# A change to a kernel

A Trainium2 kernel in raw Bass. Each change is traced through the code before it is run; then its result is given, and at the end why.

## The inputs

From the reference program:

~~~python
D_MODEL = 1024
BATCH = 1
SEQ = 256
DEPTH = 2
CHUNK = 64
NORM_EPS = 1e-6
ROPE_BASE = 10000.0
RET_HEADS = 4
RET_DK = 128
RET_DV = 128
RET_QK_W = RET_HEADS * RET_DK
RET_W = RET_HEADS * RET_DV
RET_GN_EPS = 1e-5
RWKV_HEAD = 64
RWKV_HEADS = 8
RWKV_W = RWKV_HEADS * RWKV_HEAD
RWKV_DECAY_LORA = 64
RWKV_AAA_LORA = 64
RWKV_GATE_LORA = 160
RWKV_GN_EPS = 64e-5
RWKV_SPLITS = (RWKV_W, 2 * RWKV_W, 3 * RWKV_W, 3 * RWKV_W + RWKV_DECAY_LORA, 3 * RWKV_W + RWKV_DECAY_LORA + RWKV_AAA_LORA)
RWKV_COLS = 3 * RWKV_W + RWKV_DECAY_LORA + RWKV_AAA_LORA + RWKV_GATE_LORA
MLA_HEADS = 8
MLA_Q_LORA = 256
MLA_KV_LORA = 128
MLA_NOPE = 64
MLA_ROPE = 32
MLA_V = 64
MLA_W = MLA_HEADS * MLA_V
Q_BLOCK = 128
N_BRANCH = 3
BRANCH_W = 512
IN_SIZES = (RET_QK_W, RET_QK_W, RET_W, RET_W, RWKV_COLS, MLA_Q_LORA, MLA_KV_LORA + MLA_ROPE, N_BRANCH * D_MODEL)
IN_SPLITS = tuple(np.cumsum(IN_SIZES)[:-1].tolist())
IN_COLS = sum(IN_SIZES)
D_FF = 2816
N_EXPERTS = 8
TOP_K = 2
~~~

The reference program's inputs, by name, type and shape:

~~~text
x: float32 [1, 256, 1024]
positions: int32 [1, 256]
attn_norm: float32 [2, 1024]
w_in: float32 [2, 1024, 7360]
rwkv_mu: float32 [2, 1824]
rwkv_w0: float32 [2, 512]
rwkv_w2: float32 [2, 64, 512]
rwkv_a0: float32 [2, 512]
rwkv_a2: float32 [2, 64, 512]
rwkv_g2: float32 [2, 160, 512]
rwkv_k_k: float32 [2, 512]
rwkv_k_a: float32 [2, 512]
rwkv_r_k: float32 [2, 8, 64]
rwkv_lnx_w: float32 [2, 512]
mla_q_norm: float32 [2, 256]
mla_w_qb: float32 [2, 256, 768]
mla_kv_norm: float32 [2, 128]
mla_w_kvb: float32 [2, 128, 1024]
w_branch: float32 [2, 3, 512, 1024]
w_o: float32 [2, 1024, 1024]
ffn_norm: float32 [2, 1024]
ffn_w_gate: float32 [1, 1024, 2816]
ffn_w_up: float32 [1, 1024, 2816]
ffn_w_down: float32 [1, 2816, 1024]
moe_router: float32 [1, 1024, 8]
moe_w_gate: float32 [1, 8, 1024, 3584]
moe_w_up: float32 [1, 8, 1024, 3584]
moe_w_down: float32 [1, 8, 3584, 1024]
final_norm: float32 [1024]
~~~

## The kernel

This version passes the check below. Parts that the changes do not touch are left out, as marked.

~~~python
import numpy as np
import concourse.bass as bass
from concourse import mybir
F32 = mybir.dt.float32
I32 = mybir.dt.int32
ALU = mybir.AluOpType
ACT = mybir.ActivationFunctionType
AX = mybir.AxisListType
P = 128
SEQ, D, DEPTH, CHUNK = 256, 1024, 2, 64
T = SEQ // P
KD = D // P
# ... lines 13 to 21 left out
RING = 3
# ... lines 23 to 25 left out
HALF = SLOT // 2
# ... lines 27 to 38 left out
CAP = (64, 96)
# ... lines 40 to 43 left out
def constants():
# ... lines 45 to 48 left out
    c["slots"] = np.tile(np.arange(1, max(CAP) + 1, dtype=np.float64), (P, 1))
# ... lines 50 to 135 left out
    for i in range(NH + 1):
        out += [(f"sM{i}", V)] if i < NH else [(f"kT0{hp}", A) for hp in range(4)]
        out += [(f"gt{2 + i // 8 * 2 + t}", A) for t in range(T if i in (3, NH) else 0)]
        out += [(f"oP{(i - 3) // 2}", A)] * (i > 2 and i % 2)
        out += [(f"pT{i - 1}", A)] * (i > 0)
    out += [("yT00", A), ("yT01", A)]
    for t in range(T):
        out += [(f"kT1{hp}", A) for hp in range(4)] * t
        out += [(f"M{t}{i}", V) for i in PAIRED] + [(f"br0{t}{t}", V)] + [("oP3", A)] * (t == 0)
        out += [(f"B{t}{u}", A) for u in range(len(SPREAD))]
        out += [("gt8", A), ("gt9", A), ("br210", V)] if t else [("gt6", A), ("gt7", A)]
        out += [(f"I{t}{g}", A) for g in range(2)]
        for lv in range(LEVELS):
            out += [(f"T{t}{lv}{g}", V) for g in range(2)]
            for g in range(2):
                out += [(f"X{t}{lv}{g}", V)] * (lv < LEVELS - 1) + [(f"XT{t}{lv}{g}", V)]
        out += [(("br001", "br201")[t], V), (f"Z{t}", A)] + [(f"W{t}{c}", A) for c in range(2)]
        out += [("yT10", A), ("dU20", V), ("dU21", V)] if t else []
        out += [(f"U{t}", A)]
        if t == 0:
            out += [("S1", V), ("br010", V), ("dU10", V), ("dU11", V), ("br200", V), ("S2", V)]
        else:
            out += [("S3", V), ("dU30", V), ("dU31", V), ("br211", V)]
        out += [(f"Y{t}{e}", A) for e in range(2)]
    out += [("gt10", A), ("br100", V), ("br110", V), ("yT11", V), ("gt11", A), ("br101", V), ("gT00", A), ("gT01", A)]
    out += [("br111", V), ("o00", V), ("gT10", A), ("gT11", A)]
    out += [(n, V) for n in ("o10", "o01", "fT00", "fT01", "o11")] + [("rp0", A)] * l + [("fT10", V), ("fT11", V)]
    if l == 0:
        for j in range(7):
            if j < 6:
                out += [(f"fg{j}{t}", A) for t in range(T)] + [(f"fu{j}{t}", V) for t in range(T)]
            if j > 0:
                out += [(f"hT{j - 1}{t}", V) for t in range(T)]
        out += [(f"fd{u}{t}", V) for t in range(T) for u in range(2)]
    else:
        out += [("router0", V), ("rp1", A), ("router1", V), ("rank0", V), ("rank1", V), ("count", V)]
    return [(f"{n}.{l}", e) for n, e in out]
JOBS = layer_jobs(0) + layer_jobs(1)
JOB_AT = {n: i for i, (n, _) in enumerate(JOBS)}
def place_jobs():
    bank_of, before, last = {}, {}, {b: -1 for b in range(BANKS)}
    for k, (name, _) in enumerate(JOBS):
        base, l = name.split(".")
        first, middle, final = (JOB_AT[f"{n}.{l}"] for n in ("mT00", "gt5", "gt11"))
        own = 4 if k <= middle else 2
        allowed = (5,) if base == "count" else range(5) if base in ("rank0", "rank1") else range(6) if name in ("o11.1", "fT10.1", "fT11.1", "rp0.1", "rp1.1", "router0.1", "router1.1") else range(BANKS - own, BANKS) if base in ("br001", "br201") or base.startswith("gt") else \
            range(BANKS - own) if first - 4 <= k <= final else range(BANKS)
        b = min(allowed, key=lambda i: last[i])
        bank_of[name], before[name] = b, last[b]
        last[b] = k
    return bank_of, before
BANK_OF, BEFORE = place_jobs()
PANELS = panels()
PAIRS = NE // 2
FURTHER = 6
ITEMS = NE + FURTHER
HALVES = 42
UNITS = 21
SLOTS = 10
KEPT = 9
STEADY = list(range(KEPT)) * 3 + [0, 2, 3, 4, 5, 6, 7, 1, 8, 2, 3, 4, 5, 6, 7]
ROUNDS = 4
STRAIGHT = 2
def round_end(r):
    return 8 * r + 8 if r < 3 else 28
def freed_count(k, eng):
    return sum(e == eng for _, e in JOBS[:k + 1])
def slot_tables():
    opening = [n if n < SLOTS else (n - SLOTS) % KEPT for n in range(2 * UNITS)]
# ... lines 205 to 210 stand in the diff
def slot_of(where, n):
    return TABLES[where][n]
def freed_by(where, n):
    table = TABLES[where]
    i = table[n]
    if i in table[:n]:
        return 2 * max(m for m in range(n) if table[m] == i) + 2
    earlier = TABLES[:where] if where == BETWEEN else ()
    return 2 * (max(m for m in range(2 * UNITS) if any(i == b[m] for b in (TABLES[BETWEEN], *earlier))) - 2 * UNITS) + 2
def loads_before(where, n):
    table = TABLES[where]
    i = table[n]
    if where == FIRST:
        return table[:n].count(i), 0
    return TABLES[FIRST].count(i) - TABLES[BETWEEN].count(i) + table[:n].count(i), TABLES[BETWEEN].count(i)
class Own:
    def __init__(self, eng, name, step_sem, freed_sem):
        self.eng, self.name, self.step_sem, self.freed_sem = eng, name, step_sem, freed_sem
        self.count, self.last = {}, None
    def step(self, ins, sem=None):
        sem = sem or self.step_sem
        self.count[id(sem)] = self.count.get(id(sem), 0) + 1
        ins.then_inc(sem, 1)
        self.last = (sem, self.count[id(sem)])
    def free(self, ins, job):
        self.step(ins, self.freed_sem)
        assert JOBS[JOB_AT[job]][1] == self.name
        assert self.count[id(self.freed_sem)] == freed_count(JOB_AT[job], self.name), job
    def settle(self):
        self.eng.wait_ge(*self.last)
class Signals:
    def __init__(self, nc):
        new = nc.alloc_semaphore
        self.ident_loaded = new("ident_loaded")
        self.const_loaded = new("const_loaded")
        self.pos_loaded = new("pos_loaded")
        self.mu_loaded = new("mu_loaded")
        self.vec_loaded = new("vec_loaded")
        self.early_loaded = [new(f"early{n}_loaded") for n in range(2)]
        self.o_half_loaded = new("o_half_loaded")
        self.gain_loaded = new("gain_loaded")
        self.router_loaded = new("router_loaded")
        self.fgain_loaded = new("fgain_loaded")
        self.i_hi_ready = new("i_hi_ready")
        self.i_lo_ready = new("i_lo_ready")
        self.i_half_used = new("i_half_used")
        self.i_x_hi_ready = new("i_x_hi_ready")
        self.i_x_lo_ready = new("i_x_lo_ready")
        self.f_hi_ready = new("f_hi_ready")
        self.f_lo_ready = new("f_lo_ready")
        self.f_half_used = new("f_half_used")
        self.f_x_hi_ready = new("f_x_hi_ready")
        self.f_x_lo_ready = new("f_x_lo_ready")
        self.vec_used = new("vec_used")
        self.k_hi_ready = new("k_hi_ready")
        self.k_lo_ready = new("k_lo_ready")
        self.vec_k_lo_ready = new("vec_k_lo_ready")
        self.k_x_hi_ready = new("k_x_hi_ready")
        self.k_x_lo_ready = new("k_x_lo_ready")
        self.last_y_hi_ready = new("last_y_hi_ready")
        self.m_lo_ready = new("m_lo_ready")
        self.gx_hi_ready = new("gx_hi_ready")
        self.gx_lo_ready = new("gx_lo_ready")
        self.act_g_hi_ready = new("act_g_hi_ready")
        self.pool_g_hi_ready = new("pool_g_hi_ready")
        self.g_lo_ready = new("g_lo_ready")
        self.g_used = new("g_used")
        self.product_ready = new("product_ready")
        self.freed_act = new("freed_act")
        self.freed_vec = new("freed_vec")
        self.act_step = new("act_step")
        self.vec_step = new("vec_step")
        self.pool_step = new("pool_step")
        self.out_stored = new("out_stored")
        self.angles_ready = new("angles_ready")
        self.trig_ready = new("trig_ready")
        self.sumsq_ready = new("sumsq_ready")
        self.var_ready = new("var_ready")
        self.root_ready = new("root_ready")
        self.factor_ready = new("factor_ready")
        self.shift_zero = new("shift_zero")
        self.xs_ready = new("xs_ready")
        self.lora_act_ready = new("lora_act_ready")
        self.knsq_ready = new("knsq_ready")
        self.knroot_ready = new("knroot_ready")
        self.decay_sig_ready = new("decay_sig_ready")
        self.rate_sig_ready = new("rate_sig_ready")
        self.logd_ready = new("logd_ready")
        self.exps_ready = new("exps_ready")
        self.cex_ready = new("cex_ready")
        self.scan_in_ready = new("scan_in_ready")
        self.rope_ready = new("rope_ready")
        self.gn_var_ready = new("gn_var_ready")
        self.gn_root_ready = new("gn_root_ready")
        self.ret_factor_ready = new("ret_factor_ready")
        self.ret_gate_ready = new("ret_gate_ready")
        self.ret_done = new("ret_done")
        self.qa_sumsq = new("qa_sumsq")
        self.qa_ready = new("qa_ready")
        self.mla_query_ready = new("mla_query_ready")
        self.mla_key_ready = new("mla_key_ready")
        self.masked_ready = new("masked_ready")
        self.prob_ready = new("prob_ready")
        self.scaled_ready = new("scaled_ready")
        self.merged_done = new("merged_done")
        self.blocks_ready = new("blocks_ready")
        self.x_ready = new("x_ready")
        self.state_ready = new("state_ready")
        self.rwkv_done = new("rwkv_done")
        self.y_pairs_done = new("y_pairs_done")
        self.route_exp = new("route_exp")
        self.route_diff = new("route_diff")
        self.mask_ready = new("mask_ready")
        self.items_ready = new("items_ready")
        self.sel_ready = new("sel_ready")
        self.early_sel_ready = new("early_sel_ready")
        self.pairs_ready = new("pairs_ready")
        self.low_half_loaded = {u: new(f"low_half{u}_loaded") for u in IN_HALVES}
        self.branch_half_used = new("branch_half_used")
        self.o_half_used = [new(f"o_half{j}_used") for j in range(2)]
        self.lnx_used = new("lnx_used")
        self.latent_added = new("latent_added")
        self.last_half_loaded = new("last_half_loaded")
        self.half_done = new("half_done")
        self.gathered = new("gathered")
        self.act_xg_ready = new("act_xg_ready")
        self.vec_xg_ready = new("vec_xg_ready")
        self.silu_ready = new("silu_ready")
        self.glu_ready = new("glu_ready")
        self.turned = new("turned")
        self.eht_ready = new("eht_ready")
        self.ey_ready = new("ey_ready")
        self.last_sel_ready = new("last_sel_ready")
        self.sel_turned = new("sel_turned")
        self.cur_ready = new("cur_ready")
        self.row_ready = new("row_ready")
        self.rows_ready = new("rows_ready")
# ... lines 348 to 353 stand in the diff
        self.vec_last_ready = new("vec_last_ready")
        self.scattered = new("scattered")
        self.h_added = new("h_added")
        self.half_sum_ready = new("half_sum_ready")
        self.fin_ready = new("fin_ready")
        self.router_wide = new("router_wide")
def build(nc, x, positions, all_gains, w_in, rwkv_mu, rwkv_w0, rwkv_w2, rwkv_a0, rwkv_a2, rwkv_g2, rwkv_k_k,
          rwkv_k_a, rwkv_r_k, rwkv_lnx_w, mla_w_qb, mla_w_kvb, w_branch, w_o,
          ffn_w_gate, ffn_w_up, ffn_w_down, moe_router, moe_units, final_norm, const, out):
    at = [-(-int(nc.sbuf_base) // 64) * 64]
    def sb(name, shape, dt=F32, where=None):
        size = -(-int(np.prod(shape[1:])) * 4 // 32) * 32
        if where is None:
            where = at[0]
            at[0] += size
        return nc.alloc_sbuf_tensor_at(name, shape, dt, offset=where)
    cst_at = at[0]
    cst = sb("cst", [P, CONST.shape[1]])
    gain_cols = sb("gain_cols", [P, GAIN_COLS])
    gains = gain_cols[:, 0:DEPTH * 2 * KD].rearrange("p (l g c) -> p l g c", l=DEPTH, g=2)
    mgain = gain_cols[:, DEPTH * 2 * KD:].rearrange("p (l c) -> p l c", l=DEPTH)
    cosT_at = at[0]
    cosT = sb("cosT", [P, T, 80])
    sinT = sb("sinT", [P, T, 80])
    stat = sb("stat", [P, 8, 16])
    den = sb("den", [P, NH, T])
    smax_at = at[0]
    smax = sb("smax", [P, NH, T])
    pos_i = sb("pos_i", [P, T], I32, where=smax_at)
    pos_f = sb("pos_f", [P, T], where=smax_at + 32)
    decay_end = sb("decay_end", [P, T, 4, 2])
    router = sb("router", [P, KD, NE])
    spare = sb("spare", [P, 1])
    even = 512
    at[0] = -(-at[0] // even) * even
    h = sb("h", [P, T, D])
    hnT_at = at[0]
    hnT = sb("hnT", [P, KD, SEQ])
    hn_at = at[0]
    hn = sb("hn", [P, T, D])
    y_ret = sb("y_ret", [P, T, W], where=hn_at)
    ring_at = at[0]
    ring = sb("ring", [P, RING, SLOT])
    ring_lo = sb("ring_lo", [P, RING, SLOT], F32R, where=ring_at)
    E = at[0] + -(at[0] + VEC_COLS * 4) % even
    at[0] = E
    vec = sb("vec", [P, VEC_COLS])
    pr_at = at[0]
    pr = sb("pr", [P, T, RWCOLS])
    scratch = at[0]
    prev = sb("prev", [P, T, RWCOLS])
    kk = sb("kk", [P, T, W], where=scratch)
    tmp = sb("tmp", [P, T, W], where=scratch + 4096)
    ab = sb("ab", [P, T, W], where=scratch + 8192)
    ld = sb("ld", [P, T, W])
    ec_at = at[0]
    ec = sb("ec", [P, T, W])
    enc = sb("enc", [P, T, W])
    gg = sb("gg", [P, T, W])
    y_rwkv = sb("y_rwkv", [P, T, W], where=hn_at)
    qa = sb("qa", [P, T, MLAC])
    B = at[0]
    assert pr_at % even == 0 and ec_at % even == 0 and B % (even // 2) == 0
    raw = sb("raw", [P, 4, T, W], where=B)
    qkT = sb("qkT", [P, 2, RH, T, P], where=B + 40960)
    rope_tmp = sb("rope_tmp", [P, 1024], where=B + 49152)
    ix_hi = sb("ix_hi", [P, KD, SEQ], F32R, where=ec_at - 4096)
    ix_lo = sb("ix_lo", [P, KD, SEQ], F32R, where=ec_at + 4096)
# ... lines 422 to 475 left out
    slots = [sb(f"slot{i}", [P, 2 * HALF], where=w) for i, w in enumerate(slot_at)]
    assert len(slots) == SLOTS and pr_at + 32768 <= ec_at and hn_at == hnT_at + 8192
# ... lines 478 to 499 left out
        where = small[0]
        small[0] += -(-int(np.prod(shape[1:])) * 4 // 32) * 32
        return sb(name, shape, dt, where=where)
# ... lines 503 to 541 left out
    unit_loaded = [nc.alloc_semaphore(f"unit{i}_loaded") for i in range(SLOTS)]
    slot_loaded = [nc.alloc_semaphore(f"slot{i}_loaded") for i in range(RING)]
# ... lines 544 to 565 left out
    def in_half(l, q, ring=ring):
        width = IN_PANELS[q // 2][1] * KD // 2
        return ring[:, (PANELS.index(("in", l, q // 2, 1))) % RING, width * (q % 2):width * (q % 2) + width], width
# ... lines 569 to 578 left out
    def g_quarter(l, n, ring=ring):
        return ring[:, PANELS.index(("gate", l, n // 4, 1)) % RING, QUARTER * (n % 4):QUARTER * (n % 4) + QUARTER]
# ... lines 581 to 585 left out
    def g_panel_loaded(eng, l, n):
        if n % 4 == 0:
            m = PANELS.index(("gate", l, n // 4, 1))
# ... lines 589 to 591 left out
    def k_quarter(l, n, ring=ring):
        m = PANELS.index((("branch", l, 1, 1), ("o", l, 1, 1))[n // 4])
# ... lines 594 to 629 left out
    def _(sp):
        sp.dma_start(cst[:, 0:P], const[:, 0:P]).then_inc(s.ident_loaded, 16)
        sp.dma_start(h[:, 0, :], x[0, 0:P, :]).then_inc(x_loaded[0], 16)
        def unit(e, j, u, where, part=slice(0, 2 * HALF), sem=None):
            i = slot_of(where, UNITS * j + u)
            src = moe_units[e, u:u + 1].rearrange("o q (p n) -> p (o q n)", p=P)
            sp.dma_start(slots[i][:, part], src[:, part]).then_inc(sem or unit_loaded[i], 16)
        low, high = slice(0, HALF), slice(HALF, 2 * HALF)
        def first_unit(u, part=slice(0, 2 * HALF)):
            unit(slice(0, 1), 0, u, FIRST, part, s.low_half_loaded[u] if part is low else None)
        for n, (kind, l, j, _) in enumerate(PANELS):
# ... lines 641 to 654 left out
            slot = ring[:, n % RING, :]
            sem = slot_loaded[n % RING]
            def cols(w, c0, width):
                k = w.shape[0] // P
                dst = slot[:, 0:k * width].rearrange("p (c n) -> p c n", c=k)
                sp.dma_start(dst, rows(w)[:, :, c0:c0 + width]).then_inc(sem, 16)
            if n < 2:
                c0, width = IN_PANELS[j]
                for part, loaded in ((slice(0, 4), s.early_loaded[n]), (slice(4, KD), sem)):
                    sp.dma_start(slot[:, part.start * width:part.stop * width].rearrange("p (c n) -> p c n", c=4),
                                 rows(w_in[l])[:, part, c0:c0 + width]).then_inc(loaded, 16)
                    if n == 0 and part.start == 0:
                        sp.dma_start(h[:, 1, :], x[0, P:2 * P, :]).then_inc(x_loaded[1], 16)
            elif kind == "in":
                cols(w_in[l], *IN_PANELS[j])
            elif kind == "gate":
                cols(w_in[l], C_GATE + D * BRANCHES[j // 2] + 512 * (j % 2), 512)
            elif kind == "lora":
                sp.dma_start(slot[0:64, 0:512], rwkv_w2[l]).then_inc(sem, 16)
                sp.dma_start(slot[64:128, 0:512], rwkv_a2[l]).then_inc(sem, 16)
                sp.dma_start(slot[:, 512:1024], rwkv_g2[l, 0:128, :]).then_inc(sem, 16)
                for t in range(T):
                    sp.dma_start(slot[32 * t:32 * t + 32, 1024:1536], rwkv_g2[l, 128:160, :]).then_inc(sem, 16)
            elif kind == "mla":
                sp.dma_start(slot[:, 0:1536].rearrange("p (c n) -> p c n", c=2), rows(mla_w_qb[l])).then_inc(sem, 16)
                sp.dma_start(slot[:, 1536:2560], mla_w_kvb[l]).then_inc(sem, 16)
            elif kind == "branch" and j == 2:
                sp.dma_start(slot.rearrange("p (c n) -> p c n", c=4), w_branch[l, j].rearrange("(c p) n -> p c n", p=P))\
                    .then_inc(sem, 16)
            elif kind == "branch":
                cols(w_branch[l, j], 0, D)
            elif kind == "o" and j:
                for part, loaded in ((slice(0, 4), s.o_half_loaded), (slice(4, KD), sem)):
                    sp.dma_start(slot[:, part.start * 512:part.stop * 512].rearrange("p (c n) -> p c n", c=4),
                                 rows(w_o[l])[:, part, 512:1024]).then_inc(loaded, 16)
            elif kind == "o":
                cols(w_o[l], 512 * j, 512)
            elif kind == "ffn_gate":
                cols(ffn_w_gate[0], 512 * j, FFN_COLS[j])
            elif kind == "ffn_up":
                cols(ffn_w_up[0], 512 * j, FFN_COLS[j])
            else:
                cols(ffn_w_down[0, 512 * j:512 * j + FFN_COLS[j], :], 0, D)
        sp.wait_ge(s.branch_half_used, DEPTH)
        first_unit(2, low)
        first_unit(3, low)
        sp.wait_ge(s.product_ready, JOB_AT["br111.1"] + 1)
        first_unit(2, high)
        first_unit(3, high)
        first_unit(4)
        sp.wait_ge(s.merged_done, 2 * 2 * T)
        first_unit(5)
        sp.wait_ge(s.o_half_used[0], DEPTH)
        first_unit(6, low)
        sp.wait_ge(*used_up(NPAN - 2))
        first_unit(6, high)
        sp.wait_ge(s.o_half_used[1], DEPTH)
        first_unit(7, low)
        sp.wait_ge(*used_up(NPAN - 1))
        first_unit(7, high)
        first_unit(8)
        sp.wait_ge(s.product_ready, JOB_AT["router1.1"] + 1)
        first_unit(9)
        for u in range(SLOTS, UNITS):
            if u == SLOTS:
                sp.wait_ge(s.half_done, freed_by(FIRST, u) - 1)
                first_unit(u, low)
            sp.wait_ge(s.half_done, freed_by(FIRST, u))
            first_unit(u, high if u == SLOTS else slice(0, 2 * HALF))
        sp.wait_ge(s.pairs_ready, 1)
        sp.wait_ge(s.items_ready, 1)
        sp_last = sp.value_load(pairs_of[0:1, 0:1], min_val=PAIRS - 1, max_val=ITEMS // 2 - 1)
        def item_units(e, pair, j, where, last=False):
            for u in range(UNITS):
                sp.wait_ge(s.half_done, pair * (2 * HALVES) + freed_by(where, UNITS * j + u))
# ... lines 730 to 735 stand in the diff
            return sp.value_load(items[0:1, bass.ds(i, 1)], min_val=0, max_val=NE - 1)
        middle = sp.value_load(pairs_of[0:1, 1:2], min_val=PAIRS - 2, max_val=ITEMS // 2 - 2)
        item_units(item_id(1), 0, 1, FIRST)
        with sp.Fori(0, middle) as n:
            item_units(item_id(n * 2 + 2), n + 1, 0, BETWEEN)
            item_units(item_id(n * 2 + 3), n + 1, 1, BETWEEN)
        item_units(item_id(middle * 2 + 3), middle + 1, 0, LAST)
        item_units(item_id(sp_last * 2), sp_last, 1, LAST, True)
        for t in range(T):
            for u in range(2):
                cols = slice(512 * u, 512 * u + 512)
                sp.wait_ge(s.fin_ready, 2 * t + u + 1)
                sp.dma_start(out[0, t * P:(t + 1) * P, cols], fin[:, t, cols]).then_inc(s.out_stored, 16)
        sp.wait_ge(s.out_stored, 16 * 2 * T)
    @block.gpsimd
    def _(pool):
        for t in range(T):
            pool.dma_start(pos_i[:, t:t + 1], positions[:, t * P:(t + 1) * P].rearrange("a p -> p a"))\
                .then_inc(s.pos_loaded, 16)
        pool.dma_start(router[:], moe_router[0].rearrange("(c p) n -> p c n", p=P)).then_inc(s.router_loaded, 16)
        own = Own(pool, "pool", s.pool_step, None)
        G = nc.gpsimd
        def rotate(x1, x2, c, sn, f, ready):
            own.step(G.tensor_tensor(f[0], x1, sn, ALU.mult))
            own.step(G.tensor_tensor(f[1], x2, sn, ALU.mult))
            own.step(G.tensor_tensor(f[2], x1, c, ALU.mult))
            own.step(G.tensor_tensor(f[3], x2, c, ALU.mult))
            own.settle()
            own.step(G.tensor_tensor(x1, f[2], f[1], ALU.subtract))
            own.step(G.tensor_tensor(x2, f[0], f[3], ALU.add), ready)
        own.step(G.memset(prev[0:1, 0, :], 0.0), s.shift_zero)
        pool.wait_ge(slot_loaded[2], 16)
        for l in range(DEPTH):
            if l:
                pool.wait_ge(s.merged_done, 2 * T * l)
            for name, w in (("mu", rwkv_mu[l]), ("w0", rwkv_w0[l]), ("a0", rwkv_a0[l]), ("k_k", rwkv_k_k[l]),
                            ("k_a", rwkv_k_a[l]), ("r_k", rwkv_r_k[l].rearrange("h d -> (h d)")),
                            ("lnx", rwkv_lnx_w[l])):
                if l == 0 and name == "w0":
                    pool.wait_ge(slot_loaded[RING % RING], panel_loaded(RING))
                pool.dma_start(VEC(name), w.partition_broadcast(P)).then_inc(
                    s.mu_loaded if name == "mu" else s.vec_loaded, 16)
            if l:
                read_out(pool, f"fd11.{l - 1}")
                own.step(G.memset(prev[0:1, 0, :], 0.0), s.shift_zero)
            pool.wait_ge(s.const_loaded, 16)
            pool.wait_ge(s.trig_ready, 2)
            read_out(pool, f"in5_1.{l}")
            f = [rope_tmp[:, 256 * i:256 * i + 256].rearrange("p (h e) -> p h e", h=RH) for i in range(4)]
            for t in range(T):
                for a in range(2):
                    qk = raw[:, a, t, :].rearrange("p (h e) -> p h e", h=RH)
                    if t or a:
                        own.settle()
                    rotate(qk[:, :, 0:64], qk[:, :, 64:128], each(cosT[:, t, 0:64], RH), each(sinT[:, t, 0:64], RH),
                           f, s.rope_ready if a else s.pool_step)
            read_out(pool, f"in8_1.{l}")
            for t in range(T):
                own.settle()
                rotate(qa[:, t, 384:400], qa[:, t, 400:416], cosT[:, t, 64:80], sinT[:, t, 64:80],
                       [rope_tmp[:, 16 * i:16 * i + 16] for i in range(4)], s.pool_step)
            for t in range(T):
                read_out(pool, f"mq{t}1.{l}")
                own.settle()
                f = [mrope_tmp[:, i, :].rearrange("p (h e) -> p h e", h=8) for i in range(4)]
                rotate(mq[:, t, :, 64:80], mq[:, t, :, 80:96], each(cosT[:, t, 64:80], 8),
                       each(sinT[:, t, 64:80], 8), f, s.mla_query_ready)
            for t in range(T):
                own.step(G.tensor_copy(mk[:, t, :, 64:96], each(qa[:, t, 384:416], NH)), s.mla_key_ready)
# ... lines 805 to 828 left out
    def _(act):
# ... lines 830 to 837 left out
        def copy_out(job, dst, cols=None, rows_=P, scale=1.0):
            b = product(act, job)
            src = b[0:rows_, 0:cols or 512]
            if len(dst.shape) == 3:
                src = src.rearrange("p (a b) -> p a b", a=dst.shape[1])
            own.free(A.activation(dst, src, ACT.Copy, scale=scale), job)
# ... lines 844 to 846 left out
        for l in range(DEPTH):
            if l:
                act.wait_ge(s.gain_loaded, 16)
            def in_hi(q):
                src, width = in_half(l, q)
                n = PANELS.index(("in", l, q // 2, 1))
                if q % 2 == 0 and n < 2:
                    act.wait_ge(s.early_loaded[n], 16)
                elif q % 2 == 0 or n < 2:
# ... lines 856 to 858 left out
                elif l and q < 2:
                    act.wait_ge(s.f_half_used, 18 + 4 * q)
                own.step(A.activation(i_hi[:, (q + 1) % 4, 0:width], src, ACT.Copy), s.i_hi_ready)
# ... lines 862 to 878 left out
            for j, (c0, width) in enumerate(IN_PANELS):
# ... lines 880 to 884 left out
                for t in range(T):
# ... lines 886 to 888 left out
                    elif j < 8:
# ... lines 890 to 1042 left out
            def k_high(n):
                src, m = k_quarter(l, n)
                if n == 4:
                    act.wait_ge(s.o_half_loaded, 16 * (l + 1))
                elif n in (0, 6):
                    act.wait_ge(slot_loaded[m % RING], panel_loaded(m))
                own.step(A.activation(k_hi_of(l, n)[:], src, ACT.Copy), s.k_hi_ready)
# ... lines 1050 to 1099 left out
            def ffn_high(q):
                src, width = ffn_half(q)
# ... lines 1102 to 1106 left out
                own.step(A.activation(f_hi[:, q % 4, 0:width], src, ACT.Copy), s.f_hi_ready)
# ... lines 1108 to 1167 left out
        def turn_of_two(pair, first, last):
            for j in range(2):
# ... lines 1170 to 1180 left out
                elif j:
                    pair_out(pair)
                elif first:
                    gathered_out(1)
                done_halves(act, pair, j, HALVES)
                if j or not first:
# ... lines 1187 to 1208 left out
    def _(pe):
# ... lines 1210 to 1224 left out
        def panel_of(kind, l, j):
            n = PANELS.index((kind, l, j, 1))
# ... lines 1227 to 1231 left out
        def transpose_rows(job, src, t, u, blocks=False):
            b = bank(job)
            for i in range(4):
                n = 4 * u + i
                cols = slice(n * P, n * P + P) if blocks else slice(n, D, KD)
                ins = TR(b[:, i * P:(i + 1) * P], src[:, t, cols], ident)
            done(ins)
        def transpose_tile(job, src, t, u, step):
            b = bank(job)
            for i in range(4):
                ins = TR(b[:, i * P:(i + 1) * P], src[:, t, 4 * u + i::step], ident)
            done(ins)
        def project(job, lhs, slot, k, width, t, c0=0, row=None, half_used=None):
            b = bank(job)
            w = slot[:, 0:k * (row or width)].rearrange("p (c n) -> p c n", c=k)
# ... lines 1247 to 1261 left out
        def first_half(dst, q, lo, t, width):
# ... lines 1263 to 1266 left out
            for n, (x, w) in enumerate((high, w_low, x_low) if l or t else (high, x_low, w_low)):
                if x is ix_lo:
                    pe.wait_ge(s.i_x_lo_ready, 2 * T * l + 2 * t + q + 1)
                elif n:
# ... lines 1271 to 1284 left out
        for l in range(DEPTH):
# ... lines 1286 to 1294 left out
            for j, (_, width) in enumerate(IN_PANELS):
# ... lines 1296 to 1308 left out
                for r, t in order:
# ... lines 1310 to 1313 left out
                    elif j == 1 and r == 0:
# ... lines 1315 to 1325 left out
                    elif t == T - 1:
                        ins.then_inc(s.i_half_used, 1)
            slot = panel("lora")
            for t in range(T):
                read_out(pe, f"loT{t}.{l}")
                done(M(bank(f"z{t}.{l}")[:], loT[0:64, t, 0:128], slot[0:64, 0:512], start=True, stop=True))
                done(M(bank(f"a{t}.{l}")[:], loT[64:128, t, 0:128], slot[64:128, 0:512], start=True, stop=True))
            for t in range(T):
                M(bank(f"g{t}.{l}")[:], loT[:, t, 128:256], slot[:, 512:1024], start=True, stop=False)
            for t in range(T):
                part = slice(32 * t, 32 * t + 32)
                done(M(banks[BANK_OF[f"g{t}.{l}"]][:], loT[part, t, 256:384], slot[part, 1024:1536], start=False, stop=True))
# ... lines 1338 to 1355 left out
            slot = panel("mla")
            read_out(pe, f"cT1.{l}")
            for t in range(T):
                for u in range(2):
                    project(f"mq{t}{u}.{l}", cT, slot, 2, 384, t, 384 * u, 768)
# ... lines 1361 to 1372 left out
            for t in range(T):
                for u in range(2):
                    done(M(bank(f"mk{t}{u}.{l}")[:], cT[:, 2, t * P:(t + 1) * P],
                           slot[:, 1536 + 512 * u:2048 + 512 * u], start=True, stop=True))
# ... lines 1377 to 1387 left out
            def gate_units(a, b_):
                for m in range(a, b_):
# ... lines 1390 to 1403 left out
                    elif r == 3:
# ... lines 1405 to 1408 left out
            for q, src in enumerate((mq, mk)):
                if q:
                    pe.wait_ge(s.mla_key_ready, T * (l + 1))
                for u in range(4):
                    b = bank(f"mT{q}{u}.{l}")
                    for i in range(2):
                        for t in range(T):
                            ins = TR(b[0:QK, 256 * i + 128 * t:256 * i + 128 * t + 128], src[:, t, 2 * u + i, :],
# ... lines 1417 to 1421 left out
            def turn_mixer_inputs(t):
                for hp in range(4):
                    b = bank(f"kT{t}{hp}.{l}")
                    for i, (src, c0) in enumerate(scan_in):
                        ins = TR(b[:, i * P:(i + 1) * P], src[:, t, c0 + hp * P:c0 + (hp + 1) * P], ident)
# ... lines 1427 to 1467 left out
            def branch_slot(n):
                slot = panel_of("branch", l, n)
                read_out(pe, ("yT01", "yT10", "oP3")[n] + f".{l}")
                return slot
            def branch_part(n, u, t, slot, a, b_):
# ... lines 1473 to 1475 left out
                for c in range(a, b_):
                    ins = M(dst[:], yT[n][:, c, t * P:(t + 1) * P], slot[:, D * c + 512 * u:D * c + 512 * u + 512],
# ... lines 1478 to 1480 left out
            def branch(n, slot, u, t):
                branch_part(n, u, t, slot, 0, 4)
# ... lines 1483 to 1701 left out
            if l == 0:
# ... lines 1703 to 1712 left out
                for j in range(6):
                    w_ = FFN_COLS[j]
                    for g, jobs in enumerate(("fg", "fu")):
# ... lines 1716 to 1720 left out
                        for r, t in order:
# ... lines 1722 to 1737 left out
                            elif t == T - 1:
# ... lines 1739 to 1816 left out
        first_gather(1)
        def gather(k):
            width = CAP[k]
            for c in range(KD):
                to = TURN + P * c
                for t in range(T):
                    ins = M(psum[:, to:to + width], h[:, t, c * P:c * P + P],
                            sel[:, t, CAP[0] * k:CAP[0] * k + width], start=t == 0, stop=t == T - 1)
                if c % 4 == 3:
                    ins.then_inc(s.gathered, 1)
        def gather_pair():
            for c in range(KD):
                to = 512 * (c // 3) + SEL * (c % 3)
                for t in range(T):
                    ins = M(psum[:, to:to + SEL], h[:, t, c * P:c * P + P], sel[:, t, :], start=t == 0, stop=t == T - 1)
                if c in (2, 5, 7):
                    ins.then_inc(s.gathered, 1)
        def gathered_tokens(pair, j):
            if pair is None:
                pe.wait_ge(s.act_xg_ready, 4 * (j + 1))
                if j:
                    pe.wait_ge(s.vec_xg_ready, j + 1)
            elif j == 0:
                pe.wait_ge(s.act_xg_ready, pair * 3 + 8)
                pe.wait_ge(s.vec_xg_ready, pair * 2 + 2)
        def scatter(pair, j, i, last):
            if i == 0:
                pe.wait_ge(s.rows_ready, pair * 2 + j)
                pe.wait_ge(s.ey_low_ready, pair * 2 + j)
            pe.wait_ge(s.rows_added, pair * 5 + (3 * j + i))
            for t in range(T if i == T else 1):
                for values in (ey_hi, ey_lo):
                    for p, to in enumerate(scatter_banks(j)):
                        part = slice(GROUP * p, GROUP * p + GROUP)
                        if i < T:
                            dst, at_, cols = psum[:, to:to + 512], rows_at[part, p // 2, P * i:P * i + P], slice(0, 512)
                        else:
                            dst, cols = psum[:, to + 256 * t:to + 256 * t + 256], slice(512, 768)
                            at_ = rows_at[part, 2, P * t:P * t + P]
                        ins = M(dst, at_, values[part, cols], start=values is ey_hi, stop=values is ey_lo,
                                skip_group_check=True)
            ins.then_inc(s.rows_scattered, 1)
        def spread_slots(pair, j):
            pe.wait_ge(s.cur_ready, pair * 2 + (j + 1))
            for t in range(T):
                ins = M(psum[:, TURN + 512 + P * t:TURN + 512 + P * t + P], cur[:, t:t + 1].to_broadcast([P, P]), ident,
                        start=True, stop=True)
            ins.then_inc(s.row_ready, 1)
        def turn(pair, j, k, r):
            width = 256 if r < 3 else P
            glus(pe, pair, 4 * j + r + 1)
            pe.wait_ge(s.eht_ready, pair * 8 + (4 * j + r + 1))
            for g in range(GROUPS[k]):
                part = psum[:, TURN + width * g:TURN + width * g + width].rearrange("p (q n k) -> p n q k", q=4, k=GROUP)
                for n in range(width // P):
                    at_ = width * g + P * n
                    ins = TR(part[:, n], ehm[:, r % 2, at_:at_ + P], ident)
            ins.then_inc(s.turned, 1)
        def turn_of_two(pair, first, last):
            for j in range(2):
                k = kind_of(j, last)
                where = FIRST if first else LAST if last else BETWEEN
                def half(q):
                    u = UNITS * j + q // 2
                    loads, again = loads_before(where, u)
                    halves = first and j == 0 and q // 2 in IN_HALVES
                    if halves and q % 2 == 0:
                        pe.wait_ge(s.low_half_loaded[q // 2], 16)
                    elif last and j and q == HALVES - 1:
# ... lines 1886 to 1891 stand in the diff
                    width = 512 // chunks_
                    if r == 0 and j:
                        glus(pe, pair, 4)
                    elif r == 1:
                        pe.wait_ge(s.ey_ready, pair * 2 + (j + 1))
                        if j or not first:
                            pe.wait_ge(s.rows_added, pair * 5 + (3 * j + events(j, last)))
                    elif r > 1:
                        glus(pe, pair, 4 * j + r - 1)
                    for m in range(KD // chunks_):
                        w = half(8 * r + m).rearrange("p (c q n) -> p c q n", c=chunks_, q=4)
                        if r == m == 0:
                            gathered_tokens(None if first else pair, j)
                        if first and j == r == 0 and m == 4:
                            pe.wait_ge(s.vec_xg_ready, 1)
                        for c in range(chunks_):
                            x = chunks_ * m + c
                            for i in range(GROUPS[k]):
                                o = CAP[0] * k + GROUP * i
                                to = base + width * i
                                for p in range(4):
                                    ins = M(psum[GROUP * p:GROUP * p + GROUP, to:to + width], xg[:, x, o:o + GROUP],
                                            w[:, c, p, :], start=x == 0 and to % 512 == 0, stop=x == KD - 1,
                                            skip_group_check=True)
                        ins.then_inc(s.half_done, 1)
                        if r in (1, 2) and m == 3 or r == 3 and m == 1:
                            turn(pair, j, k, r - 1)
                        if r == 0 and m in (1, 3, 5)[:events(j, last)] and (j or not first):
                            scatter(pair, j, m // 2, last)
                glus(pe, pair, 4 * j + 3)
                for m in range(14):
                    q = 28 + m
                    if m == 3:
                        turn(pair, j, k, 3)
                        if not (j and last):
                            spread_slots(pair, j)
                    w = half(q).rearrange("p (c n) -> p c n", c=2)
                    for c in range(2):
                        x = 2 * m + c
                        if x % 8 == 0:
                            pe.wait_ge(s.eht_ready, pair * 8 + (4 * j + x // 8 + 2))
                        for parts in down_parts(j, k, last):
                            for to, i, o, c0, n in parts:
                                ins = M(psum[to:to + GROUP, o:o + n], ehT[:, x, GROUP * i:GROUP * i + GROUP],
                                        w[:, c, c0:c0 + n], start=x == 0, stop=x == 27, skip_group_check=True)
                    ins.then_inc(s.half_done, 1)
                    if m == 5 and j == 0 and first:
                        pe.wait_ge(s.eht_ready, 5)
                        pe.wait_ge(s.rows_ready, 1)
                        pe.wait_ge(s.sel_ready, 2)
                        gather(1)
                    if m == 5 and j and not last:
                        pe.wait_ge(s.sel_ready, pair + 3)
                        gather_pair()
                    if m == 5 and j and last:
                        pe.wait_ge(s.last_sel_ready, 1)
                        for g in range(2):
                            for t in range(T):
                                TR(psum[:, SEQ * g + P * t:SEQ * g + P * t + P], sel4[:, t, P * g:P * g + P], ident)
                        pe.wait_ge(s.fgain_loaded, 16)
                        for c in range(KD):
                            ins = M(psum[:, 512 + P * c:512 + P * c + P], ident[0:KD, c:c + 1].to_broadcast([KD, P]),
                                    gain_rows[:], start=True, stop=True)
                        ins.then_inc(s.sel_turned, 1)
        for pair in range(STRAIGHT):
            turn_of_two(pair, pair == 0, False)
        pe.wait_ge(s.pairs_ready, 1)
        last_pair = pe.value_load(pairs_of[0:1, 0:1], min_val=PAIRS - 1, max_val=ITEMS // 2 - 1)
        with nc.Fori(STRAIGHT, last_pair, engines=bass.OrderedEngineSet([pe.engine]), hint_back_edge=True) as pair:
# ... lines 1961 to 1973 left out
    def _(dve):
# ... lines 1975 to 2034 left out
        def select_first(t):
# ... lines 2036 to 2038 left out
            step(V.tensor_scalar(sel[:, t, 0:CAP[0]], C("slots", 0, CAP[0]), rt[:, 5, t, 0:1], factor(3, t),
                                 ALU.is_equal, ALU.mult), s.sel_ready if t else s.early_sel_ready)
        for l in range(DEPTH):
            if l == 0:
                dve.wait_ge(s.gain_loaded, 16)
            def in_lo(q):
                src, width = in_half(l, q)
                dve.wait_ge(s.i_hi_ready, NIN * l + q + 1)
                lo, _ = in_half(l, q, ring_lo)
                step(tt(lo, src, i_hi[:, (q + 1) % 4, 0:width].bitcast(F32), ALU.subtract), s.i_lo_ready)
# ... lines 2049 to 2229 left out
            def gated(n, u, t):
                b = product(dve, f"br{n}{u}{t}.{l}")
                gate = sigs[n][:, u, t, :]
                read_out(dve, f"gt{4 * BRANCHES.index(n) + 2 * u + t}.{l}")
# ... lines 2234 to 2406 left out
            def ffn_low(q):
                src, width = ffn_half(q)
                dve.wait_ge(s.f_hi_ready, q + 1)
                lo, _ = ffn_half(q, ring_lo)
                step(tt(lo, src, f_hi[:, q % 4, 0:width].bitcast(F32), ALU.subtract), s.f_lo_ready)
# ... lines 2412 to 2431 left out
            if l:
                norm_factor(2 * l + 1, 0)
                for t in range(T):
                    step(V.tensor_scalar(sel[:, t, CAP[0]:P], C("slots", 0, P - CAP[0]), 0.0, None, ALU.mult))
# ... lines 2436 to 2495 left out
        def select(k, row):
            for t in range(T):
                ins = ts(sel[:, t, CAP[0] * k:CAP[0] * k + CAP[k]], C("slots", 0, CAP[k]), row(t), factor(3, t),
# ... lines 2499 to 2632 left out
        def this_item(pair, k):
            for t in range(T):
                at_ = bass.ds(pair * 2 + (k + ITEMS * t), 1)
# ... lines 2636 to 2643 left out
        def last_item(pair):
            for t in range(T):
                at_ = bass.ds(pair * 2 + ITEMS * t, 1)
                V.tensor_copy(weight[:, t:t + 1], column(comb, at_))
                ins = ts(sel4[:, t, :].rearrange("p (g q k) -> p g q k", g=2, q=4),
                         C("slots", 0, CAP[0]).rearrange("p (g k) -> p g k", g=2).unsqueeze(2)
                         .to_broadcast([P, 2, 4, GROUP]), column(spos, at_), None, ALU.is_equal)
            ins.then_inc(s.last_sel_ready, 1)
        def turn_of_two(pair, first, last):
            for j in range(2):
                k = kind_of(j, last)
                if j or not first:
                    add_rows(pair, j, last)
                for r in range(ROUNDS):
# ... lines 2658 to 2662 left out
                    elif r == 1 and j:
                        for n in range(2):
                            ins = select(n, lambda t: column(spos, bass.ds(pair * 2 + (n + 2 + ITEMS * t), 1)))
                        ins.then_inc(s.sel_ready, 1)
                    elif r == 1 and first:
                        select(1, lambda t: spos[:, t, 1:2]).then_inc(s.sel_ready, 1)
                    if r == 2 and not (j and last):
                        if first and j == 0:
# ... lines 2671 to 2678 left out
                    if first and j == 0:
                        if r == 0:
                            further_places()
                        elif r == 1:
# ... lines 2683 to 2687 left out
                elif j:
                    pair_out(pair)
                elif first:
# ... lines 2691 to 2724 left out
_INS = ["x", "positions", "gains", "w_in", "rwkv_mu", "rwkv_w0", "rwkv_w2", "rwkv_a0", "rwkv_a2", "rwkv_g2",
        "rwkv_k_k", "rwkv_k_a", "rwkv_r_k", "rwkv_lnx_w", "mla_w_qb", "mla_w_kvb", "w_branch", "w_o",
        "ffn_w_gate", "ffn_w_up", "ffn_w_down", "moe_router", "moe_units", "final_norm"]
# ... lines 2728 to 2744 left out
def kernel(**inputs):
# ... lines 2746 to 2749 left out
    for name in _INS:
        if name == "gains":
            a = gain_columns(*(np.asarray(inputs[n]) for n in ("attn_norm", "ffn_norm", "mla_q_norm", "mla_kv_norm")))
        elif name == "moe_units":
# ... lines 2754 to 2764 left out
~~~

## The check

Each version is built for the chip and then run in the instruction-level simulator with its race detector on. The run must end, and the outputs must be finite and agree with the reference within bounds. A version can fail by a data race, a semaphore race, a deadlock, NaN or inf, wrong values, a read of memory that it has not written, or a refusal by the build. The simulator fills memory that was never written with NaN and refuses most reads of bytes that still belong to an earlier tile. The race detector takes semaphore waits and drains, with what follows from them, as order. Queue order serves between TensorE's matmuls and transposes, except in the row-tile case below; on another engine it does not order a compute instruction's write after an earlier compute instruction's read, whatever the distance. It also counts as data races, when nothing orders them, two engines on one PSUM bank and 32-partition quadrant, reads included; two matmuls from different row tiles of one tiling mode into one bank and quadrant; and two Pool instructions in which different Q7 cores both read or both write the same 16 partitions, the cores being counted from each operand's start partition. A wait on an engine's compute instruction covers its earlier compute instructions. Most reads of SBUF or PSUM bytes last written under another tensor's name are refused, padding included.

## Change 1, to the kernel above

~~~diff
--- before.py
+++ after.py
@@ -205,6 +205,8 @@
     oldest = lambda table: sorted(range(KEPT), key=lambda i: max(n for n in range(2 * UNITS) if table[n] == i))
     steady = [oldest(opening)[i] for i in STEADY]
     return opening, steady, [oldest(steady)[n % KEPT] for n in range(2 * UNITS)]
+UNEVEN = (4, 10, 16)
+EVEN_ROWS = 112
 IN_HALVES = (0, 1, 2, 3, 6, 7, SLOTS)
 FIRST, BETWEEN, LAST = range(3)
 TABLES = slot_tables()
@@ -348,6 +350,7 @@
         self.rows_scattered = new("rows_scattered")
         self.acc_step = new("acc_step")
         self.rows_added = new("rows_added")
+        self.uneven_loaded = new("uneven_loaded")
         self.ey_low_ready = new("ey_low_ready")
         self.selT_ready = new("selT_ready")
         self.act_last_ready = new("act_last_ready")
@@ -730,6 +733,13 @@
                 if last and u == UNITS - 1:
                     unit(bass.ds(e, 1), j, u, where, slice(0, HALF))
                     unit(bass.ds(e, 1), j, u, where, slice(HALF, 2 * HALF), s.last_half_loaded)
+                elif where == FIRST and u in UNEVEN:
+                    slot = slots[slot_of(where, UNITS * j + u)]
+                    src = moe_units[bass.ds(e, 1), u:u + 1].rearrange("o q (p n) -> p (o q n)", p=P)
+                    sp.dma_start(slot[0:EVEN_ROWS, :], src[0:EVEN_ROWS, :])\
+                        .then_inc(unit_loaded[slot_of(where, UNITS * j + u)], 16)
+                    for r in range(EVEN_ROWS, P, 4):
+                        sp.dma_start(slot[r:r + 4, :], src[r:r + 4, :]).then_inc(s.uneven_loaded, 16)
                 else:
                     unit(bass.ds(e, 1), j, u, where)
         def item_id(i):
@@ -1886,6 +1896,8 @@
                         pe.wait_ge(s.last_half_loaded, 16)
                     elif q % 2 == 0 or halves:
                         pe.wait_ge(unit_loaded[slot_of(where, u)], pair * (16 * again) + 16 * (loads + 1))
+                        if first and j and q // 2 in UNEVEN:
+                            pe.wait_ge(s.uneven_loaded, 64 * (UNEVEN.index(q // 2) + 1))
                     return slots[slot_of(where, u)][:, HALF * (q % 2):HALF * (q % 2) + HALF]
                 for r in range(ROUNDS):
                     base, chunks_ = glu_bank(j, r), 1 if r < 3 else 2
~~~

### Trace

1. Hunks in order.
   - Constants `UNEVEN = (4, 10, 16)` and `EVEN_ROWS = 112`.
   - One new semaphore, `uneven_loaded`.
   - SP's `item_units`: for `where == FIRST` and u in UNEVEN, one whole-unit DMA becomes a DMA of rows 0–111 on `unit_loaded[slot]` plus DMAs of 4 rows each on `uneven_loaded`.
   - PE's `half(q)`: a further wait on `uneven_loaded` at 64, 128 and 192 for item 1.

2. Which calls take the new branch? `item_units(item_id(1), 0, 1, FIRST)` is the only call printed with FIRST, with pair 0 and j = 1. Item 0 goes through `first_unit`, which calls `unit` directly. The reader's condition `first and j and q // 2 in UNEVEN` selects the same item. The `last and u == UNITS - 1` arm comes first, but `last` is False here. Both sides agree.

3. Are all rows written? `range(EVEN_ROWS, P, 4)` gives 112, 116, 120 and 124, so four DMAs cover rows 112–127, and the first DMA covers 0–111. Source and destination slice the same `p` dimension, and the columns stay whole. Four DMAs at 16 each add 64 per unit; three units reach 192, matching `64 * (UNEVEN.index(q // 2) + 1)`. The total closes, and no wait lacks increments, so no hang comes from the count.

4. Does `unit_loaded` still count correctly? Each split unit adds exactly 16 to its slot's semaphore through the 112-row DMA, as `unit` did. `loads_before` is therefore undisturbed. In `half`, item 1 has `halves` False, so the new wait runs at even q only: q = 8, 20, 32. The odd half follows on the same engine and is covered.

5. Slots, from `opening = [n if n < SLOTS else (n - SLOTS) % KEPT ...]`, with SLOTS 10, KEPT 9 and n = 21 + u:
   - u = 4: n = 25, slot 15 % 9 = 6. Previous holder m = 16, so SP waits for `half_done` >= 34.
   - u = 10: n = 31, slot 21 % 9 = 3. Previous holder m = 22, so SP waits for 46.
   - u = 16: n = 37, slot 0. Previous holder m = 28, so SP waits for 58.
   The slots differ, and the overwritten halves have been consumed. The write after the earlier reads is ordered.

6. Can two split units be in flight together on the one semaphore? PE reaches unit 4 of item 1 at global half 42 + 8 = 50, so its wait for `uneven_loaded` >= 64 stands after 50 halves are done. SP may issue unit 10's pieces once `half_done` reaches 46. Reaching 46 means PE consumed units up to n = 22; it says nothing about n = 25 having landed.
   Between these, SP issues n = 26 to 30 under waits 36, 38, 40, 42 and 44, all lower than 46. No printed SP wait in this loop is on `uneven_loaded` or on slot 6's load. Unit 10's four DMAs therefore may be issued before PE's wait of 64 passes, while unit 4's four have not all landed.

7. Does the SP queue order the increments? The Trainium skill's DMA page says completion is not FIFO per issuing engine, and that two DMAs in flight sharing one semaphore let a later one's early increments fill an earlier one's count. It asks for one semaphore per in-flight slot. A 4-row piece can use at most k = 4 engines here, and on HWDGE the sequencer writes the remaining 16 − k at once. With k = 4 each, unit 4's pieces give 48 immediately and unit 10's give another 48. The count can then be 96, above 64, with no piece of unit 4 landed. The wait of 64 is thus one that different increments can meet.

8. Does the other wait close it? `unit_loaded[6]` covers only the 112-row DMA; it does not cover the four small ones, whose engines finish independently. The line closes nothing for rows 112–127.

9. The next pair repeats the fault. Unit 16's pieces may start at `half_done` 58, while PE's wait for 128 stands before half 42 + 20 = 62. The spacing of 6 units is shorter than the 9-slot reuse, so neither later unit is held back until the earlier wait has passed. By contrast, the 192 wait needs every increment and is sound.

10. Weighing: coverage, slot reuse, totals and DMA operands hold. The fault is the shared `uneven_loaded` with partial thresholds 64 and 128 while later increments are unordered with those waits. Stale rows in the matmul would be a consequence on some timings; the ambiguous wait exists in the program's order itself. The forecast is a semaphore race at PE's wait for 64, with a data race on slot 6's last rows as the next candidate.

Verdict before the run: it fails with a semaphore race (chance of passing: 6 in 100).

### Result

The version failed with a semaphore race.

~~~text
SemaphoreRace: PE (I-8662) waits for semaphore $215 uneven_loaded >= 64, which can be met by SP (I-449) (incremented it to 16), SP (I-454) (incremented it to 32), SP (I-459) (incremented it to 48), SP (I-464) (incremented it to 64) and also by SP (I-505) (incremented it to 80), SP (I-510) (incremented it to 96), SP (I-515) (incremented it to 112), SP (I-520) (incremented it to 128): on hardware the wait may pass after either.
~~~

## Trying a fix

Step 6 found it: SP (I-449) to (I-464) are unit 4's four pieces, and SP (I-505) to (I-520), raising uneven_loaded from 64 to 128, are unit 10's. PE's wait for 64 needs a semaphore that only unit 4 raises; step 9's threshold of 128 needs the same.

~~~diff
--- before.py
+++ after.py
@@ -351,5 +351,5 @@
         self.acc_step = new("acc_step")
         self.rows_added = new("rows_added")
-        self.uneven_loaded = new("uneven_loaded")
+        self.uneven_loaded = {u: new(f"uneven{u}_loaded") for u in UNEVEN}
         self.ey_low_ready = new("ey_low_ready")
         self.selT_ready = new("selT_ready")
@@ -740,5 +740,5 @@
                         .then_inc(unit_loaded[slot_of(where, UNITS * j + u)], 16)
                     for r in range(EVEN_ROWS, P, 4):
-                        sp.dma_start(slot[r:r + 4, :], src[r:r + 4, :]).then_inc(s.uneven_loaded, 16)
+                        sp.dma_start(slot[r:r + 4, :], src[r:r + 4, :]).then_inc(s.uneven_loaded[u], 16)
                 else:
                     unit(bass.ds(e, 1), j, u, where)
@@ -1898,5 +1898,5 @@
                         pe.wait_ge(unit_loaded[slot_of(where, u)], pair * (16 * again) + 16 * (loads + 1))
                         if first and j and q // 2 in UNEVEN:
-                            pe.wait_ge(s.uneven_loaded, 64 * (UNEVEN.index(q // 2) + 1))
+                            pe.wait_ge(s.uneven_loaded[q // 2], 64)
                     return slots[slot_of(where, u)][:, HALF * (q % 2):HALF * (q % 2) + HALF]
                 for r in range(ROUNDS):
~~~

Each of units 4, 10 and 16 of item 1 now has its own semaphore, raised by four DMAs to exactly 64, so each wait needs all four pieces and no other increment can meet it. Later loads of those slots follow half_done, which follows the wait. The new risk is two more semaphores: the message numbers this one 215 of 256, and likely some thirty are allocated after it. A fault hidden by the first one seems unlikely. Chance of passing: 92 in 100.

The patched version passed the check.

The run confirms that the patch cures the fault (it was not run on a chip), at the price of two more semaphores and no added wait; the build accepted them. The forecast's "some thirty" later semaphores guesses at left-out lines. "only unit 4 raises" asks too much: unit 16's pieces wait for `half_done` 58, past the wait for 64, so they could share it. No run tested the wait for 128 alone.

## Why change 1 failed

The rule that decides the case: an increment that a wait does not count is harmless when it is ordered after the wait or after the increments that the wait counts. SP's gate of 46 gives neither. Before the change, `unit_loaded[i]` kept each slot's loads apart, since the next load of a slot followed the `half_done` of its previous reader.

A chip could be harmed: rows 112 to 127 of slot 6 could still hold the earlier unit's weights when the matmul reads them (not run). On trn2 the Trainium skill's DMA page reports stale partitions from this pattern.

The trace in hindsight. The cause was reached. Steps 6 and 7 decided it and hold: SP's gate against PE's position, then the DMA page's warning on shared semaphores. The slots, gates and totals recount as the trace has them. The result settles the wait for 64 only; step 9's wait for 128 follows from the code, and the message does not name it. The patched version has neither ambiguity. The possible stale read in step 10 is also absent there, since the wait needs all four pieces.

To carry over. When a load is split into several DMAs that share one semaphore across successive buffers, check whether the producer's gate for the next buffer can open before the consumer's wait for the current one has passed; if it can, a partial threshold is safe only where the later increments are ordered after the counted ones.
